# A change to a kernel

A Trainium2 kernel in raw Bass. Each change is traced through the code before it is run; then its result is given, and at the end why.

## The inputs

From the reference program:

~~~python
D_MODEL = 2048
BATCH = 1
SEQ = 512
DEPTH = 1
CTX_LEN = 256
GRID_W = 64
D_MIX = D_MODEL
D_GDN = D_MIX // 2
D_RWKV = D_MIX - D_GDN
GDN_HEAD = 128
GDN_HEADS = D_GDN // GDN_HEAD
RWKV_HEAD = 64
RWKV_HEADS = D_RWKV // RWKV_HEAD
CONV_K = 5
CHUNK = 64
LORA_W = 96
LORA_A = 96
EPS = 1e-6
GN_EPS = 64e-5
GDN_COLS = 4 * D_GDN + 4 * GDN_HEADS
RWKV_SHIFT_COLS = 3 * D_RWKV + 2 * LORA_W + 2 * LORA_A
RWKV_COLS = RWKV_SHIFT_COLS + D_RWKV
IN_COLS = GDN_COLS + RWKV_COLS
_first_inputs = first_inputs
_narrow_inputs = first_inputs
D_MIX_2 = D_MODEL
HEAD_DIM = 64
D_ATTN = D_MIX_2 // 2
D_CONV = D_MIX_2 - D_ATTN
N_Q_HEADS = D_ATTN // HEAD_DIM
N_KV_HEADS = 4
GQA_GROUP = N_Q_HEADS // N_KV_HEADS
D_KV = N_KV_HEADS * HEAD_DIM
WINDOW = 128
BLOCK = 128
CONV_WIDTH = 31
CONV_GROUPS = D_CONV // HEAD_DIM
N_BUCKETS = 32
MAX_DISTANCE = 128
LN_EPS = 1e-5
ALPHA = (2.0 * DEPTH) ** 0.25
BETA = (8.0 * DEPTH) ** -0.25
D_IN = sum(SPLIT_SIZES)
_first_inputs_2 = second_inputs
def setup_inputs(seed=0):
    out = dict(first_inputs(seed))
    for name, value in second_inputs(seed + 1).items():
        if name != "x":
            out[name + "_2"] = value
    return out
def setup_inputs(seed=0):
    import zlib
    import numpy as np
    out = dict(_drawn_inputs(seed))
    spreads = {}
    factors = {'sinks_2': 2.88, 'conv_b_2': 8.0}
    for name, (base, spread) in spreads.items():
        noise = np.random.default_rng([zlib.crc32(name.encode()), seed]).standard_normal(out[name].shape)
        drawn = base * np.exp(spread * noise) if base else spread * noise
        out[name] = jnp.asarray(drawn.astype(out[name].dtype))
    for name, factor in factors.items():
        out[name] = (out[name] * factor).astype(out[name].dtype)
    return out
~~~

## The kernel

This version passes the check below. Parts that the changes do not touch are left out, as marked.

~~~python
import math
from contextlib import ExitStack
import concourse.bass as bass
from concourse import mybir
F32 = mybir.dt.float32
F32R = mybir.dt.float32r
ALU = mybir.AluOpType
ACT = mybir.ActivationFunctionType
AX_X = mybir.AxisListType.X
P = 128
D = 2048
KT = D // P
LAT, CTX = 512, 256
TOK = LAT + CTX
GH = 8
PAIRS = 8
# ... lines 17 to 20 left out
UN = 6
# ... lines 22 to 37 left out
def program(nc, io, out):
    ctx = ExitStack()
    with ctx:
        def sb(name, shape, dtype=F32, scope=ctx):
            return scope.enter_context(nc.sbuf_tensor(name, shape, dtype))
        def pb(name, shape):
            return ctx.enter_context(nc.psum_tensor(name, shape, F32))
        def sem(name):
            return ctx.enter_context(nc.semaphore(name))
# ... lines 47 to 49 left out
        gate = sb("gate", [P, KT])
        gc = sb("gc", [P, GH, 6, UN])
        RP = sb("RP", [P, PAIRS, R_NPAR])
        mod2 = sb("mod2", [P, 48])
        csk = sb("csk", [P, 3 * KT])
# ... lines 55 to 57 left out
        first, work = ctx.enter_context(ExitStack()), ctx.enter_context(ExitStack())
        hT = mixers.enter_context(nc.sbuf_tensor("hT", [P, KT, TOK], F32, side="right"))
        ring = sb("ring", [P, RING, HK, P], scope=first)
        arena = sb("arena", [P, io["arena"]], scope=first)
# ... lines 62 to 66 left out
        C = io["cst_at"]
        ident = cst[:, C["ident"]:C["ident"] + P]
        ones = cst[:, C["ones"]:C["ones"] + P]
# ... lines 70 to 77 left out
        def pr(name, n=1, k=0):
            return par[:, Q[name] + k:Q[name] + k + n]
        gate_rows = nc.dram_tensor("gate_rows", [3, 2, GH, GT], F32, kind="Internal").ap()
# ... lines 81 to 83 left out
        ydram = nc.dram_tensor("ydram", [16, P, LAT], F32, kind="Internal").ap()
# ... lines 85 to 87 left out
        at = [0]
        def carve(*shape):
            n = 1
            for s in shape:
                n *= s
            v = env["arena"][:, at[0]:at[0] + n]
            at[0] += n
            assert at[0] <= env["arena"].shape[1], at[0]
            if len(shape) == 1:
                return v
            names = "abcd"[:len(shape)]
            return v.rearrange("p (" + " ".join(names) + ") -> p " + " ".join(names),
                               **{k: s for k, s in zip(names[1:], shape[1:])})
        S = {}
# ... lines 102 to 104 left out
        ga_d = nc.dram_tensor("ga_d", [GH, P, 3 * TOK + LAT], F32, kind="Internal").ap()
        gv_d = nc.dram_tensor("gv_d", [GH, P, TOK], F32, kind="Internal").ap()
        gs_d = nc.dram_tensor("gs_d", [GH, P, GS_N], F32, kind="Internal").ap()
        nr_d = nc.dram_tensor("nr_d", [GH, 10, P], F32, kind="Internal").ap()
        rk_d = nc.dram_tensor("rk_d", [PAIRS, 2, 3, P, 2, UN, 64], F32, kind="Internal").ap()
        rx_d = nc.dram_tensor("rx_d", [PAIRS, 2, P, 2, UN, 64], F32, kind="Internal").ap()
        rv_d = nc.dram_tensor("rv_d", [PAIRS, 2, P, 2, UN, 64], F32, kind="Internal").ap()
        re_d = nc.dram_tensor("re_d", [PAIRS, 2, P, 2, UN], F32, kind="Internal").ap()
        rb_d = nc.dram_tensor("rb_d", [PAIRS, P, LAT], F32, kind="Internal").ap()
        rz_d = nc.dram_tensor("rz_d", [PAIRS, P, LAT], F32, kind="Internal").ap()
# ... lines 115 to 122 left out
                env["arena"] = sb("arena_b", [P, GATES], scope=gates_work)
# ... lines 124 to 129 left out
                env["arena"] = sb("arena_p", [P, WORK], scope=halves_of_h)
            if prefixes == "rg":
                halves_of_h.close()
                env["arena"] = sb("arena_r", [P, CORE], scope=work)
# ... lines 134 to 140 left out
                env["arena"] = sb("arena2", [P, io["arena"] - KT * LAT - 4 * HK * P])
# ... lines 142 to 147 left out
def phase_mod(nc, e):
    io, hT, par, cst, gate, mod2, carve, pr = (e[k] for k in ("io", "hT", "par", "cst", "gate", "mod2", "carve", "pr"))
    S, pj, xu, tp8, ones, ident, rows = (e[k] for k in ("S", "pj", "xu", "tp8", "ones", "ident", "rows"))
# ... lines 151 to 272 left out
            dve.tensor_tensor(mod[:], modc[:, 0:32, 0:2], pr("b_ada", 64).rearrange("p (n s) -> p n s", s=2), ALU.add).then_inc(S["a_d"], 1)
# ... lines 274 to 285 left out
def phase_gates(nc, e):
    io, hT, carve, S, pj, rows = (e[k] for k in ("io", "hT", "carve", "S", "pj", "rows"))
# ... lines 288 to 307 left out
    with nc.Block() as block:
# ... lines 309 to 356 left out
        def _(dve):
# ... lines 358 to 383 left out
            for d in range(2):
                first = 15 if d else 0
# ... lines 386 to 428 left out
def delta_core(nc, e, free):
    io, S, xu, tp, pjl, pjc, ident, ones, lmask, incl, pr = (
# ... lines 431 to 437 left out
        at, view = [0], free[name]
        def carve(*shape):
            n = 1
            for s in shape:
                n *= s
            at[0] += n
            assert at[0] <= view.shape[1], (name, at[0], view.shape[1])
            return shaped(view[:, at[0] - n:at[0]], *shape) if len(shape) > 1 else view[:, at[0] - n:at[0]]
        return carve
    soon, carve, last = carver("soon"), carver("then"), carver("last")
    A = soon(3 * TOK + LAT)
    k_a, KB, q_a = A[:, 0:TOK], shaped(A[:, TOK:3 * TOK], 2, TOK), A[:, 3 * TOK:3 * TOK + LAT]
    G = shaped(free["G"], 2, TOK)
    ET = shaped(free["ET"], 2, UN, P)
# ... lines 452 to 455 left out
    T = carve(2, UN, P)
# ... lines 457 to 459 left out
    KL = [carve(2, UN, P) for _ in range(2)]
# ... lines 461 to 471 left out
    gate, mod2, acc = e["gate"], e["mod2"], e["arena"][:, CORE - 16 * 512:].rearrange("p (g c) -> p g c", c=512)
    shares = pjc[:, 0:64]
    NT, NX = 8, 6
    def size(l):
        return 8 << l
    def delta_sync(sp):
        def load_a(a):
            if a:
                sp.wait_ge(S["g_mt"], a)
                sp.wait_ge(S["g_d"], a)
            sp.dma_start(A, ga_d[a]).then_inc(S["g_la"], 16)
            for d in range(2):
                sp.dma_start(G[:, d, 0:LAT], gate_rows[0, d, a, 0:LAT].partition_broadcast(P)).then_inc(S["g_lg"], 16)
                sp.dma_start(G[:, d, LAT:TOK], gate_rows[0, d, a, GC:GT].partition_broadcast(P)).then_inc(S["g_lg"], 16)
# ... lines 486 to 531 left out
    def delta_tensor(pe):
# ... lines 533 to 590 left out
        def scan(m):
# ... lines 592 to 594 left out
            for j in range(UN):
# ... lines 596 to 603 left out
                for d in range(2):
                    u = G_ORDER[d][j]
                    if j == 0:
                        pe.wait_ge(S["g_tt"], m * NT + NT - 1 + d)
# ... lines 608 to 616 left out
                if j >= 2:
                    if j > 2:
                        pe.wait_ge(S["g_o"], m * 8 + 2 * (j - 2))
                    elif m:
# ... lines 621 to 627 left out
        def rest(heads_out):
            for n in range(18):
                start(1, n)
# ... lines 631 to 644 stand in the diff
        def start(a, n):
            if n == 0:
                act.wait_ge(S["g_d"], a + 1)
                act.activation(ET[:], ET[:], ACT.Relu, scale=-1.0).then_inc(S["g_e"], 1)
                act.wait_ge(S["g_e"], 2 * a + 1)
                act.activation(ET[:], ET[:], ACT.Exp, scale=-1.0)
                act.activation(tail[a % 3][:], tail[a % 3][:], ACT.Exp).then_inc(S["g_e"], 1)
        def invert(b, n):
            if n in G_TURN:
                l = G_TURN.index(n)
                s = size(l)
                for d in range(2):
                    act.wait_ge(S["g_tr"], b * NT + l * 2 + d + 1)
                    o, i = (halves(TT[b % 2][:, d], s, 1 - d), halves(tp[:, d], s, 1 - d)) if l else (T[:, d], tp[:, d])
                    act.activation(o, i, ACT.Copy).then_inc(S["g_tt"], 1)
        def norm(m, n):
# ... lines 661 to 663 left out
            elif n == 2:
# ... lines 665 to 697 left out
    def delta_vector(dve):
# ... lines 699 to 738 left out
        def invert(b, n):
# ... lines 740 to 758 left out
            elif n in (G_VALUES, G_KEYS):
                w = n - G_VALUES
                dve.wait_ge(S["g_vk"], 2 * b + w + 1)
                for d in range(2):
                    dst, c = (KL[b % 2][:, d], tail[b % 3][:, d]) if w else (bV[b % 2][:, d], gc[:, b, 2 + d])
# ... lines 764 to 817 left out
        def rest(heads_out):
            dve.memset(eps[:], 1e-6).then_inc(S["g_v0"], 1)
            for n in range(18):
                if n in OUT_DVE:
                    heads_out(OUT_DVE.index(n))
                invert(0, n) if n < 3 else None
                start(1, n)
# ... lines 825 to 837 stand in the diff
def stream(sp, e, src, half, tiles, start=0):
    ring, w_loaded, w_used = e["ring"], e["w_loaded"], e["w_used"]
    with sp.Fori(start, tiles // 2) as i:
# ... lines 841 to 845 left out
def split_weights(pool, e, done, loaded, first, halves_n):
    S, ring, w_loaded, w_used = (e[k] for k in ("S", "ring", "w_loaded", "w_used"))
    hi, lo = e["parts"]
    one = e["ones"][:, 0:1].to_broadcast([P, HK * P])
    with pool.Fori(0, halves_n // RING) as i:
        for s in range(RING):
# ... lines 852 to 854 left out
            pool.wait_ge(S[done], DONE + first + i * RING + s - 1)
            pool.tensor_tensor(h, w, one, ALU.mult).then_inc(S[done + "h"], 1)
            pool.wait_ge(S[done + "h"], first + i * RING + s + 1)
            pool.tensor_tensor(l, w, h.bitcast(F32), ALU.subtract).then_inc(w_used, 1)
def column_tile(pe, e, done, lat, ready, each=None):
    S, high, low, w_used = (e[k] for k in ("S", "high", "low", "w_used"))
    w_high, w_low = e["parts"]
    for hf in range(2):
        pe.wait_ge(w_used, ready + hf)
        wh, wl = w_high[:, hf], w_low[:, hf]
        for k in range(HK):
# ... lines 866 to 869 left out
            ah, al = high[:, kk], low[:, kk]
            pe.matmul(lat, wh[:, c], ah, start=kk == 0, stop=False)
            pe.matmul(lat, wh[:, c], al, start=False, stop=False)
# ... lines 873 to 884 stand in the diff
        eng.dma_start(e["lb_d"][:, g].rearrange("u (i j) -> i u j", j=16),
                      LT[s].rearrange("p d u t -> p (d u) t")[:, :, at:at + 16]).then_inc(S[q + "_h1"], 16)
def blocks_in(sp, e, S, q, a, LBr, LB):
    sp.wait_ge(S[q + "_h1"], 128 * a + 128)
    for d, dst in enumerate((LBr[0:48], LB[64:112])):
        sp.dma_start(dst, e["lb_d"][6 * d:6 * d + 6].rearrange("u g c -> (u g) c")).then_inc(S[q + "_h2"], 16)
# ... lines 891 to 905 left out
def begin_blocks(dve, S, q, a, ZB, first):
    if not first:
# ... lines 908 to 934 left out
def half_tile(pe, e, lat, ctxp, s, hf):
    high, low, wh, wl = (e[k] for k in ("high", "low", "wh", "wl"))
    for k in range(HK):
        kk = hf * HK + k
        for n, (w, a) in enumerate(((wh, high), (wh, low), (wl, high))):
            first, final = kk == 0 and n == 0, kk == KT - 1 and n == 2
# ... lines 941 to 945 left out
    S = e["S"]
# ... lines 947 to 951 left out
    S = e["S"]
# ... lines 953 to 968 left out
def phase_proj(nc, e):
    io, carve, S, pj, xu, tp8, blk, istk, rst, RP, pr = (
        e[k] for k in ("io", "carve", "S", "pj", "xu", "tp8", "blk", "istk", "rst", "RP", "pr"))
    C, cst, unused = (e[k] for k in ("C", "cst", "unused"))
    rk_d, rx_d, rv_d, re_d, rb_d, rz_d = (e[k] for k in ("rk_d", "rx_d", "rv_d", "re_d", "rb_d", "rz_d"))
# ... lines 974 to 1002 left out
    gate_rows, nr_d, ga_d, gv_d, gs_d, ones, ident = (
# ... lines 1004 to 1018 left out
    with nc.Block() as block:
# ... lines 1020 to 1140 left out
                    half_tile(pe, e, lats[b][:, 0:LAT], ctxs[b][:, 0:CTX] if ctx else None, 2 * b + hf, hf).then_inc(S["p_done"], 1)
# ... lines 1142 to 1218 left out
        def _(act):
# ... lines 1220 to 1229 left out
            def scaled(h, j):
                src, dst = raws[j], mixed[j]
# ... lines 1232 to 1406 left out
        def _(dve):
# ... lines 1408 to 1437 left out
                dve.tensor_tensor(sg, cs, sg, ALU.subtract).then_inc(S["p_cs"], 1)
# ... lines 1439 to 1453 left out
                dve.tensor_tensor(gi[:, 0:LAT], r, gi[:, 0:LAT], ALU.mult).then_inc(S["p_x"], 1)
# ... lines 1455 to 1529 left out
                dve.scalar_tensor_tensor(kds, r, prm(i, R_RK), kds, ALU.mult, ALU.mult).then_inc(S["p_rk"], 1)
# ... lines 1531 to 1536 left out
                dve.tensor_tensor(kds, v[:, 0:LAT], up[0][:, 0:LAT], ALU.mult).then_inc(S["p_bv"], 1)
# ... lines 1538 to 1562 left out
            for j in range(4):
                x = (raw_k, raw_v)[j % 2]
                weights(2 * j + 4)
                dve.wait_ge(S["p_ev"], j + 1)
                link(dve.tensor_scalar(lora[part, j], x[part], lc[part, j, 0:1], None, ALU.mult))
                shift(dve, lora[:, j], x, lc[:, j], 6, part)
                shift(dve, lora[:, j], x, lc[:, j], 4, part).then_inc(S["p_mix"], 1)
# ... lines 1570 to 1575 left out
            mixes(0, 1, "p_kr")
            weights(16)
            mixes(0, 2, "p_mv")
# ... lines 1579 to 1583 left out
            dve.wait_ge(S["p_mix"], 4)
            dve.wait_ge(S["p_split"], 2 * TILES)
OUT_DVE, OUT_ACT, OUT_AT = (0, 2, 4, 9), (0, 2, 4, 11), 7
def phase_rwkv(nc, e):
    io, carve, S, pj, xu, tp8, istk, RP = (
        e[k] for k in ("io", "carve", "S", "pj", "xu", "tp8", "istk", "RP"))
    rk_d, rx_d, rv_d, re_d, rb_d, rz_d, ydram, unused = (
# ... lines 1591 to 1600 stand in the diff
    RX, MB, MC = ([carve(2, NL[hh], 64) for hh in range(2)] for _ in range(3))
    eg = [carve(2, UN) for _ in range(2)]
    Xs = carve(2, UN, 32)
    e["at"][0] = max(e["at"][0], at_set + 19800)
    at_out = e["at"][0]
    Oc, osq = carve(8, 64), carve(8, 64)
# ... lines 1607 to 1615 stand in the diff
    incl64, strict64 = (bmask[:, 12 + q * 128:140 + q * 128].rearrange("p (d t) -> p d t", d=2) for q in range(2))
    rp = carve(R_NPAR)
    mean, rstd = carve(8), carve(8)
    eps = carve(1)
    arena = e["arena"]
    free = dict(Z=Z, LBr=LBr, LB=LB, ZBr=ZBr, ZB=ZB, tm=tm, bmask=bmask[:, 0:8], soon=soon, G=G, LT=delta_LT, ET=ET,
                then=arena[:, at_set:at_out], last=arena[:, at_out:at_kept])
    delta_sync, delta_tensor, delta_scalar, delta_vector = delta_core(nc, e, free)
    csk, acc = e["csk"], e["arena"][:, CORE - 16 * 512:].rearrange("p (g c) -> p g c", c=512)
# ... lines 1625 to 1629 left out
    HEADS = (slice(0, 64), slice(64, 128))
    MERGE = 3
    NT, NX = 2 * MERGE, 2 * MERGE - 2
# ... lines 1633 to 1637 left out
    def slot(hh, j, d):
        return r_slots(d, hh).index(chunk(hh, j, d))
    def lmask64(level, d):
        at = 12 + 2 * 2 * 64 + ((level - 4) * 2 + d) * 32
        return bmask[:, at:at + 32]
    def load_set(eng, a, there):
        i, hh = a // 2, a % 2
        eng.dma_start(RX[hh][:].rearrange("p d u t -> p d (u t)"), rx_d[i, hh, :, :, 0:NL[hh]].rearrange("p d u t -> p d (u t)")).then_inc(there, 16)
        eng.dma_start(KX[hh][:].rearrange("p d u t -> p (d u t)"), rk_d[i, hh, 0].rearrange("p d u t -> p (d u t)")).then_inc(there, 16)
        eng.dma_start(V[hh][:].rearrange("p d u t -> p (d u t)"), rv_d[i, hh].rearrange("p d u t -> p (d u t)")).then_inc(there, 16)
        eng.dma_start(eg[hh][:].rearrange("p d u -> p (d u)"), re_d[i, hh].rearrange("p d u -> p (d u)")).then_inc(there, 16)
    def set_there(eng, a):
        if a:
            eng.wait_ge(S["r_lp"], a * SET)
        else:
            eng.wait_ge(S["r_ls"], SET)
# ... lines 1654 to 1657 left out
    with nc.Block() as block:
        @block.gpsimd
        def _(pool):
            for n, name in enumerate(("r_y", "r_st")):
                pool.memset(unused[:, n:n + 1], 0.0).then_inc(S[name], 1)
            def weights(x):
                pool.dma_start(late[:, x % LATE], io["w_ada"][8 + x // 16, :, x % 16]).then_inc(S[f"r_lw{x % LATE}"], 16)
            for x in range(LATE):
                weights(x)
# ... lines 1667 to 1680 stand in the diff
        @block.sync
# ... lines 1682 to 1690 stand in the diff
                sp.dma_start(z[:], rz_d[i]).then_inc(S["r_lb"], 16)
            def blocks_there(a):
                sp.wait_ge(S["r_pa"], a * 2 + 2)
                blocks_out(sp, e, S, "r", a, LT[a % 2], range(4))
                blocks_in(sp, e, S, "r", a, LBr, LB)
            def blocks_back(a):
                inverse_out(sp, e, S, "r", a, ZBr, ZB)
# ... lines 1698 to 1711 stand in the diff
        @block.tensor
        def _(pe):
            delta_start, delta_rest = delta_tensor(pe)
            def done(last, sem):
                for ins in last:
# ... lines 1717 to 1726 stand in the diff
                if name == "BT":
# ... lines 1728 to 1745 stand in the diff
                                          start=True, stop=True) for hs in HEADS]
# ... lines 1747 to 1754 stand in the diff
                        last = [pe.matmul(o[hs, d, u], T[hs, d, u] if l else TT[a % 2][hs, d, u], istk[hs], start=True, stop=True)
                                for hs in HEADS]
# ... lines 1757 to 1766 stand in the diff
                        last = [pe.matmul(o[hs, d, u], LT[a % 2][hs, d, u], T[hs, d, u], start=True, stop=True) for hs in HEADS]
                    done(last, "r_x")
            def right(a, l):
                o = bank(a, f"right{l}")
                for d in range(2):
                    pe.wait_ge(S["r_xs"], a * NX + (l - 1) * 2 + d + 1)
                    for u in range(UN):
# ... lines 1774 to 1786 stand in the diff
                    right(a, R_RIGHT.index(n) + 1)
            def scan(i, hh, fill):
                m = i * 2 + hh
                O = outs[i % 2]
                for j in range(UN):
                    at = [(d, chunk(hh, j, d), slot(hh, j, d)) for d in range(2)]
                    if j == 0:
                        set_there(pe, m)
                        pe.wait_ge(S["r_tt"], m * NT + NT)
                    for d, c, u in at:
                        for hs in HEADS:
                            pe.matmul(W_[hs, d], LC[hh][hs, d, u], V[hh][hs, d, u], start=d == 0, stop=False, skip_group_check=True)
                    pe.wait_ge(S["r_s"], states_by(m, j))
                    for d, c, u in at:
                        last = [pe.matmul(W_[hs, d], KX[hh][hs, d, u], St[hs, d], start=False, stop=True, skip_group_check=True) for hs in HEADS]
                    done(last, "r_w")
                    for d, c, u in at:
                        for hs in HEADS:
                            pe.matmul(DS_[hs, d], CT[hh][hs, d, u], V[hh][hs, d, u], start=d == 0, stop=False, skip_group_check=True)
                    for d, c, u in at:
                        for hs in HEADS:
                            pe.matmul(DS_[hs, d], istk[hs], St[hs, d], start=False, stop=False, skip_group_check=True)
                    for d, c, u in at:
                        if c < 8:
                            begins = hh == 0 and j == 4 and d == 0
                            if begins and i >= 2:
                                pe.wait_ge(S["r_y"], i)
# ... lines 1814 to 1833 left out
            def heads_out(i):
                pe.wait_ge(S["r_yx"], i + 1)
                for c in range(8):
                    last = [pe.matmul(outs[i % 2][hs, c], Oc[hs, c], istk[hs], start=True, stop=True) for hs in HEADS]
                done(last, "r_yt")
            def pair(i, more, first=False):
                def fill0(n):
                    prepare(i * 2 + 1, n)
                    if n == OUT_AT and not first:
# ... lines 1843 to 1850 left out
            products(0)
# ... lines 1852 to 1855 left out
                pair(i, True)
            pair(PAIRS - 1, False)
            delta_rest(lambda: heads_out(PAIRS - 1))
# ... lines 1859 to 1881 stand in the diff
                    for d in range(2):
# ... lines 1883 to 1888 stand in the diff
                    act.wait_ge(S["r_w"], m * 12 + 2 * j + 2)
                    if j:
                        act.wait_ge(S["r_sa"], m * 12 + 2 * j)
                    act.activation(W[:], W_, ACT.Copy, scale=-1.0).then_inc(S["r_wc"], 1)
                    if j == 0 and m + 1 < 2 * PAIRS:
                        load_set(act, m + 1, S["r_lp"])
                    for n in range(3 * j, 3 * j + 3):
                        fill(n)
            def heads_out(i, n):
                if n == 0:
                    act.wait_ge(S["r_oc"], i + 1)
                    act.activation(osq[:].rearrange("p c t -> p (c t)"), Oc[:].rearrange("p c t -> p (c t)"), ACT.Square).then_inc(S["r_sq"], 1)
                elif n == 1:
                    act.wait_ge(S["r_vr"], i + 1)
                    act.activation(rstd[:], rstd[:], ACT.Sqrt, bias=eps[:], scale=1.0 / 64).then_inc(S["r_sd"], 1)
                elif n == 2:
                    act.wait_ge(S["r_lb"], i * 32 + 32)
                    act.activation(zs[:], z[:], ACT.Sigmoid).then_inc(S["r_zs"], 1)
                else:
                    act.wait_ge(S["r_y"], 1 + i + 1)
                    act.dma_start(ydram[i + 8], ybuf[:]).then_inc(S["r_st"], 16)
            def pair(i, more, first=False):
# ... lines 1911 to 1930 left out
        def _(dve):
            delta_start, delta_rest = delta_vector(dve)
            n_ = [0]
            def link(ins):
                n_[0] += 1
                ins.then_inc(S["r_v"], 1)
                dve.wait_ge(S["r_v"], n_[0])
            dve.memset(eps[:], 64e-5).then_inc(S["r_v0"], 1)
            dve.memset(LB, 0.0).then_inc(S["r_v0"], 1)
            dve.wait_ge(S["r_v0"], 2)
            dve.wait_ge(S["r_b16"], 16)
            def group(a, name, n):
                hh, o = a % 2, bank(a, name)
                dve.wait_ge(S["r_q"], a * 6 + 2 * n + 2)
                dst, mask, nu = {"LC": (LC, strict64, UN), "MB": (MB, incl64, NL[hh]), "MC": (MC, incl64, NL[hh])}[name]
                dve.tensor_tensor(dst[hh][:], o[:, :, 0:nu], mask.unsqueeze(2).to_broadcast([P, 2, nu, 64]), ALU.mult).then_inc(S["r_pd"], 1)
            def spread(a):
                dve.wait_ge(S["r_h4"], 64 * a + 64)
                dve.tensor_tensor(TT[a % 2][:].rearrange("p d u (b j) -> p (d u) b j", j=16),
                                  Z[:].rearrange("p d u j -> p (d u) j").unsqueeze(2).to_broadcast([P, 2 * UN, 4, 16]),
                                  bmask[:, 8:12].unsqueeze(1).unsqueeze(3).to_broadcast([P, 2 * UN, 4, 16]), ALU.mult).then_inc(S["r_t"], 2)
            def blocks(a, n):
                if n == R_TURNED:
                    begin_blocks(dve, S, "r", a, ZB, a == 0)
                    blocks_turn(dve, S, "r", a, LBr, LB)
                for k in R_STEPS.get(n, ()):
                    step_blocks(dve, S, "r", a, k, LB, ZB, tm)
# ... lines 1958 to 1968 stand in the diff
                    for d in range(2):
                        dve.wait_ge(S["r_x"], a * 2 * NX + (l - 1) * 4 + 2 * d + 2)
                        mk = lmask64(l + 3, d).rearrange("p (n b) -> p n b", b=b).unsqueeze(1).to_broadcast([P, UN, 32 // b, b])
                        dve.tensor_tensor(Xs[:, d].rearrange("p u (n b) -> p u n b", b=b), halves(o[:, d], b, d), mk, ALU.mult).then_inc(S["r_xs"], 1)
                if n in R_RIGHT:
                    l = R_RIGHT.index(n) + 1
                    b, o = 8 << l, bank(a, f"right{l}")
                    for d in range(2):
                        dve.wait_ge(S["r_u"], a * 2 * NX + (l - 1) * 4 + 2 * d + 2)
                        v = halves(T[:, d], b, d)
                        dve.tensor_tensor(v, v, o[:, d, :, 0:32].rearrange("p u (n b) -> p u n b", b=b), ALU.add).then_inc(S["r_t"], 1)
            def scan(i, hh, fill):
                m = i * 2 + hh
                egs = eg[hh][:].rearrange("p d u -> p (d u)")
                for j in range(UN):
# ... lines 1984 to 1987 left out
                    dve.wait_ge(S["r_sa"], m * 12 + 2 * j + 2)
                    dve.tensor_copy(SA[j % 2][:], SA_).then_inc(S["r_sac"], 1)
                    fill(3 * j + 1)
                    dve.wait_ge(S["r_ds"], m * 12 + 2 * j + 2)
                    dve.tensor_tensor(St[:], DS_, egs[:, u0:u1 + 1:u1 - u0].unsqueeze(2).to_broadcast([P, 2, 64]), ALU.mult).then_inc(S["r_s"], 1)
                    fill(3 * j + 2)
            def heads_out(i, n):
                O, yT = outs[i % 2], outs[i % 2].rearrange("p c t -> p (c t)")
                if n == 0:
                    dve.wait_ge(S["r_o"], outs_by(2 * i + 1))
# ... lines 1998 to 2000 left out
                    dve.tensor_tensor(Oc[:], O, mean.unsqueeze(2).to_broadcast([P, 8, 64]), ALU.subtract).then_inc(S["r_oc"], 1)
                elif n == 1:
                    dve.wait_ge(S["r_sq"], i + 1)
                    dve.tensor_reduce(rstd[:], osq[:], AX_X, ALU.add).then_inc(S["r_vr"], 1)
                elif n == 2:
                    dve.wait_ge(S["r_sd"], i + 1)
                    link(dve.reciprocal(rstd[:], rstd[:]))
                    dve.tensor_tensor(Oc[:], Oc[:], rstd.unsqueeze(2).to_broadcast([P, 8, 64]), ALU.mult).then_inc(S["r_yx"], 1)
                    dve.wait_ge(S["r_zs"], i + 1)
                    link(dve.tensor_tensor(z[:], z[:], zs[:], ALU.mult))
                else:
                    dve.wait_ge(S["r_yt"], 2 * i + 2)
                    link(dve.scalar_tensor_tensor(bv[:], yT, rp[:, R_GG:R_GG + 1], bv[:], ALU.mult, ALU.add))
                    dve.wait_ge(S["r_st"], 1 + i * 16)
                    dve.scalar_tensor_tensor(ybuf[:], bv[:], rp[:, R_GB:R_GB + 1], z[:], ALU.add, ALU.mult).then_inc(S["r_y"], 1)
            def pair(i, more, first=False):
# ... lines 2017 to 2025 stand in the diff
                def fill1(n):
                    if more:
                        prepare(i * 2 + 2, n)
                        blocks(i * 2 + 3, n)
                    else:
                        delta_start(0, n)
                if i:
                    dve.wait_ge(S["r_s"], i * 13)
                dve.memset(St[:], 0.0).then_inc(S["r_s"], 1)
                scan(i, 0, fill0)
                scan(i, 1, fill1)
            for n in range(18):
# ... lines 2038 to 2043 stand in the diff
            pair(PAIRS - 1, False)
            delta_rest(lambda n: heads_out(PAIRS - 1, n))
def phase_out(nc, e):
    io, carve, S, pj, gate, mod2, pr, ones = (e[k] for k in ("io", "carve", "S", "pj", "gate", "mod2", "pr", "ones"))
# ... lines 2048 to 2170 left out
def phase_two(nc, e):
    io, ring, carve, S, pj, xu, tp8, pr, ones, ident, mod2, out = (
# ... lines 2173 to 2217 left out
    with nc.Block() as block:
# ... lines 2219 to 2262 left out
        def _(pe):
# ... lines 2264 to 2269 left out
            for i in range(4):
# ... lines 2271 to 2276 left out
                def scores(h):
                    if h >= 2:
                        pe.wait_ge(S["n_at"], i * 2 + h // 2)
                    hs = slice(64 * (h % 2), 64 * (h % 2) + 64)
# ... lines 2281 to 2293 left out
                def values(h):
# ... lines 2295 to 2297 left out
                    hs = slice(64 * (h % 2), 64 * (h % 2) + 64)
# ... lines 2299 to 2378 left out
        def _(act):
# ... lines 2380 to 2403 left out
            for i in range(4):
# ... lines 2405 to 2425 left out
                T = 8 * i
# ... lines 2427 to 2512 left out
        def _(dve):
# ... lines 2514 to 2539 left out
            def unit(u):
# ... lines 2541 to 2556 left out
            def gate(i, j):
# ... lines 2558 to 2640 left out
            for t in range(EARLY):
                dve.wait_ge(S["n_done"], DONE + A + 4 * BODY + 16 + EARLY + t + 1)
                dve.scalar_tensor_tensor(X[:, t], early[t], mod2[:, 32 + t:33 + t], X[:, t], ALU.mult, ALU.add).then_inc(S["z_r"], 1)
# ... lines 2644 to 2649 left out
            with dve.Fori(2, KT // 2) as i:
                for t in range(2):
                    dve.wait_ge(S["n_done"], DONE + A + 4 * BODY + 16 + i * RING + 2 * t + 2)
                    x = X[:, bass.ds(i * 2 + t, 1)].rearrange("p a t -> p (a t)")
                    dve.scalar_tensor_tensor(x, banks[t], mod2[:, bass.ds(i * 2 + t + 32, 1)], x, ALU.mult, ALU.add).then_inc(S["z_r"], 1)
# ... lines 2655 to 2659 left out
PHASES = [(phase_mod, "a"), (phase_gates, "b"), (phase_proj, "pq"), (phase_rwkv, "rg"),
          (phase_out, "o"), (phase_two, "nz")]
SEMS = """a_par a_cst a_rows a_zero a_add a_x a_sig a_sq a_ss a_eps a_rt a_scl a_xn a_h a_hc a_cs a_mc a_d a_used a_row a_turn a_w0 a_w1 a_w2 a_w3 a_w4 a_w5 a_w6 a_w7
# ... lines 2663 to 2669 stand in the diff
def constants():
    import numpy as np
    cols, at, n = [], {}, 0
# ... lines 2673 to 2675 left out
        at[name] = n
# ... lines 2677 to 2680 left out
    add("ones", np.ones((P, P)))
# ... lines 2682 to 2822 left out
WORK, CORE = 14608, 49440
DV_R = 19
~~~

## The check

Each version is built for the chip and then run in the instruction-level simulator with its race detector on. The run must end, and the outputs must be finite and agree with the reference within bounds. A version can fail by a data race, a semaphore race, a deadlock, NaN or inf, wrong values, a read of memory that it has not written, or a refusal by the build. The simulator fills memory that was never written with NaN and refuses most reads of bytes that still belong to an earlier tile.

## Change 1, to the kernel above

~~~diff
--- before.py
+++ after.py
@@ -631,14 +631,13 @@
                 invert(0, n)
                 if n == OUT_AT:
                     heads_out()
-                if 1 < n:
-                    if n == 2:
-                        pe.wait_ge(S["r_lu"], 256)
-                    for q in range(4 * n - 8, 4 * n - 4):
-                        last = pe.matmul(shares[:, q:q + 1], acc[:, q // 4, q % 4 * P:q % 4 * P + P], ones[:, 0:1], start=True, stop=True)
-            last.then_inc(S["g_sh"], 1)
             for m in range(GH):
                 scan(m)
+            for q in range(64):
+                if q % 4 == 0:
+                    pe.wait_ge(S["r_lu"], 4 * q + 16)
+                last = pe.matmul(shares[:, q:q + 1], acc[:, q // 4, q % 4 * P:q % 4 * P + P], ones[:, 0:1], start=True, stop=True)
+            last.then_inc(S["g_sh"], 1)
             norm(GH - 1, 1)
         return start, rest
     def delta_scalar(act):
@@ -825,13 +824,13 @@
                 invert(0, n) if n >= 3 else None
             dve.wait_ge(S["r_st"], 1 + 16 * PAIRS)
             start(2, 0)
-            dve.wait_ge(S["g_sh"], 1)
-            dve.tensor_tensor(gate[:], shares[:, 0:KT], pr("b_ada", 96).rearrange("p (n s) -> p n s", s=2)[:, 32:48, 0], ALU.add)
-            dve.tensor_tensor(mod2[:], shares[:, KT:64], pr("b_ada2", 48), ALU.add).then_inc(S["g_md"], 1)
             for m in range(GH):
                 scan(m)
             for n in range(4, 6):
                 norm(GH - 1, n)
+            dve.wait_ge(S["g_sh"], 1)
+            dve.tensor_tensor(gate[:], shares[:, 0:KT], pr("b_ada", 96).rearrange("p (n s) -> p n s", s=2)[:, 32:48, 0], ALU.add)
+            dve.tensor_tensor(mod2[:], shares[:, KT:64], pr("b_ada2", 48), ALU.add).then_inc(S["g_md"], 1)
             dve.wait_ge(S["g_md"], 1)
         return start, rest
     return delta_sync, delta_tensor, delta_scalar, delta_vector
@@ -873,12 +872,12 @@
             last = pe.matmul(lat, wl[:, c], ah, start=False, stop=kk == KT - 1)
         last.then_inc(S[done], 1)
 STEPS = 15
-LATE = 4
-R_STEPS = {12: range(0, 3), 13: range(3, 6), 14: range(6, 9), 15: range(9, 12), 16: range(12, 15)}
-R_BT, R_CT, R_LC, R_MB, R_MC, R_SPREAD, R_NEXT, R_TURNED, R_DONE = 0, 2, 1, 3, 4, 4, 8, 12, 17
-R_TURN, R_LEFT, R_RIGHT = (5, 9, 12), (6, 10), (7, 11)
+LATE = 3
+R_STEPS = {5: range(0, 2), 6: range(2, 4), 7: range(4, 6), 8: range(6, 8), 9: range(8, 10), 11: range(10, 13), 12: range(13, 15)}
+R_SPREAD, R_BT, R_NEXT, R_LC, R_CT, R_MB, R_MC, R_TURNED, R_DONE = 0, 0, 1, 2, 4, 6, 9, 5, 12
+R_TURN, R_LEFT, R_RIGHT = (1, 7, 11), (3, 8), (5, 10)
 R_ORDER_OF = {name: n for n, name in enumerate(
-    ("BT", "LC", "CT", "MB", "MC", "turn0", "left1", "right1", "next", "turn1", "left2", "right2", "turn2"))}
+    ("BT", "turn0", "next", "LC", "left1", "CT", "right1", "MB", "turn1", "left2", "MC", "right2", "turn2"))}
 def blocks_out(eng, e, S, q, a, LT, of):
     for g in of:
         s, at = slice(16 * g, 16 * g + 16), 16 * g % LT.shape[3]
@@ -1591,10 +1590,10 @@
         e[k] for k in ("rk_d", "rx_d", "rv_d", "re_d", "rb_d", "rz_d", "ydram", "unused"))
     NL = [r_lat(0), r_lat(1)]
     unit = 2 * UN * P
-    soon, G, delta_LT = carve(3 * unit), carve(unit), carve(unit)
-    at_key = e["at"][0]
-    KA, BX, CX, T = (carve(2, UN, 64) for _ in range(4))
-    ET = e["arena"][:, at_key:at_key + unit]
+    KA, BX, CX = ([carve(2, UN, 64) for _ in range(2)] for _ in range(3))
+    soon = e["arena"][:, 0:3 * unit]
+    G, delta_LT, ET = carve(unit), carve(unit), carve(unit)
+    T = carve(2, UN, 64)
     LT = [carve(2, UN, 64) for _ in range(2)]
     at_set = e["at"][0]
     KX, V, BT, CT, LC, TT = ([carve(2, UN, 64) for _ in range(2)] for _ in range(6))
@@ -1607,9 +1606,9 @@
     z, zs, bv, ybuf = carve(LAT), carve(LAT), carve(LAT), carve(LAT)
     W, St = carve(2, 64), carve(2, 64)
     SA = [carve(2, 64) for _ in range(2)]
-    late = carve(LATE, 512)
     e["at"][0] = max(e["at"][0], at_out + 6200)
     at_kept = e["at"][0]
+    late = carve(LATE, 512)
     Z = carve(2, UN, 16)
     LBr, LB, ZBr, ZB, tm = (carve(256) for _ in range(5))
     bmask = carve(12 + 2 * 2 * 64 + 2 * 2 * 32)
@@ -1667,14 +1666,14 @@
             for x in range(256):
                 m, k = x // 16, x % 16
                 which = 0 if m < 4 else 2
-                c, a = csk[:, 3 * k + which:3 * k + which + 1], acc[:, m]
+                c, a, w = csk[:, 3 * k + which:3 * k + which + 1], acc[:, m], late[:, x % LATE]
                 pool.wait_ge(S[f"r_lw{x % LATE}"], x // LATE * 16 + 16)
                 if k == 0:
-                    pool.tensor_scalar(a, late[:, x % LATE], c, None, ALU.mult).then_inc(S["r_lu"], 1)
+                    pool.tensor_scalar(a, w, c, None, ALU.mult).then_inc(S["r_lu"], 1)
                 else:
-                    pool.tensor_scalar(late[:, x % LATE], late[:, x % LATE], c, None, ALU.mult).then_inc(S["r_l2"], 1)
+                    pool.tensor_scalar(w, w, c, None, ALU.mult).then_inc(S["r_l2"], 1)
                     pool.wait_ge(S["r_l2"], x - m)
-                    pool.tensor_tensor(a, late[:, x % LATE], a, ALU.add).then_inc(S["r_lu"], 1)
+                    pool.tensor_tensor(a, w, a, ALU.add).then_inc(S["r_lu"], 1)
                 pool.wait_ge(S["r_lu"], x + 1)
                 if x + LATE < 256:
                     weights(x + LATE)
@@ -1682,9 +1681,9 @@
         def _(sp):
             def load_a(a, of=(0, 1, 2)):
                 for q in of:
-                    dst = (KA, BX, CX)[q]
+                    dst = (KA, BX, CX)[q][a % 2]
                     sp.dma_start(dst[:].rearrange("p d u t -> p (d u t)"),
-                                 rk_d[a // 2, a % 2, q].rearrange("p d u t -> p (d u t)")).then_inc(S["r_la"], 16)
+                                 rk_d[a // 2, a % 2, q].rearrange("p d u t -> p (d u t)")).then_inc(S[("r_la", "r_lc")[a % 2]], 16)
             def load_rest(i):
                 sp.wait_ge(S["r_y"], 1 + i)
                 sp.dma_start(bv[:], rb_d[i]).then_inc(S["r_lb"], 16)
@@ -1698,14 +1697,16 @@
                 inverse_in(sp, e, S, "r", a, Z)
             load_a(0, (0, 1))
             sp.dma_start(bmask, io["base16"]).then_inc(S["r_b16"], 16)
+            load_a(1)
             blocks_there(0)
             blocks_back(0)
             for a in range(1, 2 * PAIRS):
+                blocks_there(a)
+                if a + 1 < 2 * PAIRS:
+                    sp.wait_ge(S["r_q"], a * 6)
+                    load_a(a + 1)
                 if a % 2 == 0:
                     load_rest(a // 2 - 1)
-                sp.wait_ge(S["r_q"], a * 6)
-                load_a(a)
-                blocks_there(a)
                 blocks_back(a)
             load_rest(PAIRS - 1)
             delta_sync(sp)
@@ -1717,10 +1718,12 @@
                     ins.then_inc(S[sem], 1)
             def products(a):
                 o = bank(a - 1, "next")
-                pe.wait_ge(S["r_la"], a * 48 + 48)
+                if a:
+                    pe.wait_ge(S["r_pe"], a * 2 - 1)
+                pe.wait_ge(S[("r_la", "r_lc")[a % 2]], a // 2 * 48 + 48)
                 for d in range(2):
                     for u in range(UN):
-                        last = [pe.matmul(o[hs, d, u], BX[hs, d, u], KA[hs, d, u], start=True, stop=True) for hs in HEADS]
+                        last = [pe.matmul(o[hs, d, u], BX[a % 2][hs, d, u], KA[a % 2][hs, d, u], start=True, stop=True) for hs in HEADS]
                     done(last, "r_p")
             def group(a, name):
                 hh, o = a % 2, bank(a, name)
@@ -1728,18 +1731,15 @@
                     if a:
                         pe.wait_ge(S["r_t"], a * NT)
                 elif name == "LC":
-                    if a:
-                        pe.wait_ge(S["r_tt"], a * NT)
-                    else:
-                        pe.wait_ge(S["r_pa"], 2)
+                    pe.wait_ge(S["r_tt"], a * NT + 2)
                 elif name == "CT":
-                    pe.wait_ge(S["r_pe"], a * 2 + 1)
+                    pe.wait_ge(S["r_pd"], a * 3 + 1)
                 elif name == "MB":
-                    pe.wait_ge(S["r_pd"], a * 3 + 1)
+                    pe.wait_ge(S["r_pe"], a * 2 + 2)
                     set_there(pe, a)
                 else:
-                    pe.wait_ge(S["r_pe"], a * 2 + 2)
-                left, right = {"BT": (BX, None), "CT": (CX, None), "LC": (CX, KA), "MB": (BX, RX[hh]), "MC": (CX, RX[hh])}[name]
+                    pe.wait_ge(S["r_tt"], a * NT + 4)
+                left, right = {"BT": (BX[hh], None), "CT": (CX[hh], None), "LC": (CX[hh], KA[hh]), "MB": (BX[hh], RX[hh]), "MC": (CX[hh], RX[hh])}[name]
                 for d in range(2):
                     for u in range(NL[hh] if name in ("MB", "MC") else UN):
                         last = [pe.matmul(o[hs, d, u], left[hs, d, u], istk[hs] if right is None else right[hs, d, u],
@@ -1747,8 +1747,12 @@
                 done(last, "r_p" if right is None else "r_q")
             def turn_back(a, l):
                 o = bank(a, f"turn{l}")
-                if l == 0:
-                    pe.wait_ge(S["r_pd"], a * 3 + 2)
+                if l == 0 and a:
+                    pe.wait_ge(S["r_tt"], a * NT)
+                elif l == 0:
+                    pe.wait_ge(S["r_pa"], 2)
+                elif l == 2:
+                    pe.wait_ge(S["r_pd"], a * 3 + 3)
                 for d in range(2):
                     pe.wait_ge(S["r_t"], a * NT + l * 2 + d + 1)
                     for u in range(UN):
@@ -1757,10 +1761,12 @@
                     done(last, "r_tr")
             def left(a, l):
                 o = bank(a, f"left{l}")
-                if l == 1:
-                    pe.wait_ge(S["r_pd"], a * 3 + 3)
+                if l == 2:
+                    pe.wait_ge(S["r_pd"], a * 3 + 2)
                 elif a + 1 < 2 * PAIRS:
                     pe.wait_ge(S["r_pa"], (a + 1) * 2 + 2)
+                else:
+                    pe.wait_ge(S["r_pe"], a * 2 + 1)
                 for d in range(2):
                     pe.wait_ge(S["r_tt"], a * NT + (l - 1) * 2 + d + 1)
                     for u in range(UN):
@@ -1774,13 +1780,15 @@
                         last = [pe.matmul(o[hs, d, u, 0:32], TT[a % 2][hs, d, u], Xs[hs, d, u], start=True, stop=True) for hs in HEADS]
                     done(last, "r_u")
             def prepare(a, n):
-                for at, name in ((R_BT, "BT"), (R_LC, "LC"), (R_CT, "CT"), (R_MB, "MB"), (R_MC, "MC")):
+                if n == R_BT:
+                    group(a, "BT")
+                if n in R_TURN:
+                    turn_back(a, R_TURN.index(n))
+                if n == R_NEXT and a + 1 < 2 * PAIRS:
+                    products(a + 1)
+                for at, name in ((R_LC, "LC"), (R_CT, "CT"), (R_MB, "MB"), (R_MC, "MC")):
                     if n == at:
                         group(a, name)
-                if n == R_NEXT and a + 1 < 2 * PAIRS:
-                    products(a + 1)
-                if n in R_TURN:
-                    turn_back(a, R_TURN.index(n))
                 if n in R_LEFT:
                     left(a, R_LEFT.index(n) + 1)
                 if n in R_RIGHT:
@@ -1859,23 +1867,21 @@
         @block.scalar
         def _(act):
             delta_start, delta_rest = delta_scalar(act)
-            act.dma_start(CX[:].rearrange("p d u t -> p (d u t)"), rk_d[0, 0, 2].rearrange("p d u t -> p (d u t)")).then_inc(S["r_la"], 16)
+            act.dma_start(CX[0][:].rearrange("p d u t -> p (d u t)"), rk_d[0, 0, 2].rearrange("p d u t -> p (d u t)")).then_inc(S["r_la"], 16)
             load_set(act, 0, S["r_ls"])
             act.wait_ge(S["r_v0"], 2)
             def products(a):
                 o = bank(a - 1, "next")
                 for d in range(2):
-                    act.wait_ge(S["r_p"], a * 8 + 2 * d + 2)
+                    act.wait_ge(S["r_p"], a * 8 + 2 * d if a else 2 * d + 2)
                     act.activation(LT[a % 2][:, d], o[:, d], ACT.Copy).then_inc(S["r_pa"], 1)
                 act.wait_ge(S["r_pa"], a * 2 + 2)
                 blocks_out(act, e, S, "r", a, LT[a % 2], range(4, 8))
             def prepare(a, n):
                 if n in (R_BT, R_CT):
                     dst, name = (BT, "BT") if n == R_BT else (CT, "CT")
-                    act.wait_ge(S["r_p"], a * 8 + (6 if n == R_BT else 8))
+                    act.wait_ge(S["r_p"], a * 8 + (6 if n == R_BT else 12 if a + 1 < 2 * PAIRS else 8))
                     act.activation(dst[a % 2][:], bank(a, name), ACT.Copy).then_inc(S["r_pe"], 1)
-                if n == R_NEXT and a + 1 < 2 * PAIRS:
-                    products(a + 1)
                 if n in R_TURN:
                     l = R_TURN.index(n)
                     o, b = bank(a, f"turn{l}"), 8 << l
@@ -1883,6 +1889,8 @@
                         act.wait_ge(S["r_tr"], a * 2 * NT + l * 4 + 2 * d + 2)
                         t, s = (halves(TT[a % 2][:, d], b, 1 - d), halves(o[:, d], b, 1 - d)) if l else (T[:, d], o[:, d])
                         act.activation(t, s, ACT.Copy).then_inc(S["r_tt"], 1)
+                if n == R_NEXT and a + 1 < 2 * PAIRS:
+                    products(a + 1)
             def scan(i, hh, fill):
                 m = i * 2 + hh
                 for j in range(UN):
@@ -1958,11 +1966,11 @@
                 if n == R_DONE:
                     inverse_turn(dve, S, "r", a, ZBr, ZB)
             def prepare(a, n):
+                if n == R_SPREAD:
+                    spread(a)
                 for q, (at, name) in enumerate(((R_LC, "LC"), (R_MB, "MB"), (R_MC, "MC"))):
                     if n == at:
                         group(a, name, q)
-                if n == R_SPREAD:
-                    spread(a)
                 if n in R_LEFT:
                     l = R_LEFT.index(n) + 1
                     b, o = 8 << l, bank(a, f"left{l}")
@@ -2017,9 +2025,6 @@
                 def fill0(n):
                     if n in OUT_DVE and not first:
                         heads_out(i - 1, OUT_DVE.index(n))
-                    if first and n < 3:
-                        for q in range(R_TURNED + 2 * n, R_TURNED + 2 * n + 2):
-                            blocks(1, q)
                     prepare(i * 2 + 1, n)
                     if more:
                         blocks(i * 2 + 2, n)
@@ -2038,6 +2043,7 @@
                 blocks(0, n)
             for n in range(18):
                 prepare(0, n)
+                blocks(1, n)
             pair(0, True, True)
             for i in range(1, PAIRS - 1):
                 pair(i, True)
@@ -2663,7 +2669,7 @@
 b_h b_l b_z b_w b_out b_scan b_x b_p b_tr b_ea b_y b_v b_gc b_ex b_eg
 g_b16 g_d g_ds g_e g_la g_lc g_lg g_lt g_ltc g_lv g_m g_mt g_mtc g_o g_oo g_rt g_s g_sa g_sac g_sh g_md g_sq g_ss g_st g_t g_tr g_tt g_u g_v g_v0 g_vk g_vkc g_w g_wc g_x g_xs g_y g_z g_h1 g_h2 g_h3 g_h4 g_fl g_fb g_zm
 q_conv q_nc q_nl q_ns q_pre q_ps q_rc q_rows q_rw q_sig q_silu q_sq q_ss q_st q_v0 q_vs q_zs q_zz q_tr
-p_bs p_bv p_bz p_cs p_done p_ev p_ex p_hi p_ka p_kr p_lo p_lw p_mix p_mv p_out p_pre p_rk p_rt p_sg p_split p_sq p_ss p_th p_v p_v0 p_vc p_vs p_vt p_vx p_w0 p_w1 p_x p_zs r_b16 r_ds r_la r_lb r_ls r_lp r_m r_o r_oc r_p r_pa r_pe r_q r_s r_sa r_sac r_sd r_sq r_st r_t r_tr r_tt r_u r_v r_v0 r_vr r_w r_wc r_x r_xs r_y r_yt r_yx r_z r_zero r_zs r_lu r_l2 r_lw0 r_lw1 r_lw2 r_lw3 r_h1 r_h2 r_h3 r_h4 r_fl r_fb r_zm r_pd
+p_bs p_bv p_bz p_cs p_done p_ev p_ex p_hi p_ka p_kr p_lo p_lw p_mix p_mv p_out p_pre p_rk p_rt p_sg p_split p_sq p_ss p_th p_v p_v0 p_vc p_vs p_vt p_vx p_w0 p_w1 p_x p_zs r_b16 r_ds r_la r_lc r_lb r_ls r_lp r_m r_o r_oc r_p r_pa r_pe r_q r_s r_sa r_sac r_sd r_sq r_st r_t r_tr r_tt r_u r_v r_v0 r_vr r_w r_wc r_x r_xs r_y r_yt r_yx r_z r_zero r_zs r_lu r_l2 r_lw0 r_lw1 r_lw2 r_lw3 r_h1 r_h2 r_h3 r_h4 r_fl r_fb r_zm r_pd
 o_y0 o_y1 o_y2 o_y3 o_y4 o_y5 o_y6 o_y7 o_w o_x o_xx o_r o_ss o_sq o_v o_rt o_n o_h o_b o_bd o_bm o_done o_doneh o_yh o_yl o_hh o_hl
 n_done n_doneh n_hi n_vt n_ysh n_ysl n_xa n_xs n_pw n_kv n_dup n_ev n_at n_sc n_p n_tr n_pt n_pv n_y n_ks n_cv n_m n_x n_u n_v0 n_v
 z_g z_gm z_xs z_s z_sq z_ss z_u z_y z_r z_c z_rt z_n z_i z_m z_rr z_o z_st""".split()
~~~

### Trace

1. Hunks in order.
- Delta PE `rest`: the 64 `shares` matmuls (PSUM `pjc[:, 0:64]`) move behind all `scan(m)`. The `r_lu` wait becomes `4 * q + 16`.
- Delta DVE `rest`: the `g_sh` wait and the `gate`/`mod2` adds move behind scans and norms.
- Constants: `LATE` 3, new `R_*` turns, new `R_ORDER_OF`.
- Carving: `KA`, `BX`, `CX` doubled, under `soon`; `G`, `delta_LT`, `ET` separate; `late` behind `at_kept`.
- Pool: alias `w` only.
- SP: loads by parity on `r_la`/`r_lc`, new loop order.
- PE: new waits in `products`, `group`, `turn_back`, `left`; new order in `prepare`.
- ACT: `r_p` counts, `products` behind the turn.
- DVE: `spread` first, `blocks(1, n)` beside `prepare(0, n)`.
- `SEMS`: `r_lc` added.

2. Does `4 * q + 16` cover `acc[:, q // 4]`? For q=0 it is 16, and m=0 ends at x=15 (`r_lu`=16). For q=32 it is 144, and m=8 ends at x=143. For q=60 it is 256. It matches.

3. Can the DVE adds deadlock at the end? PE's shares wait only on Pool, then raise `g_sh`. DVE's norms 4 and 5 come before the `g_sh` wait and may need PE's `norm(GH - 1, 1)`, which does not wait on `g_md` in any printed line. No cycle is printed.

4. Is `pjc[:, 0:64]` free after `scan(7)`? The bank map of the delta scan and norms is left out. If DVE's last read of a scan result lay there, nothing printed would hold PE back. If `norm(GH - 1, 1)` wrote there, the shares would be lost. This remains open.

5. `late` with three slots: x=0,3,6 use slot 0, and the wait is `x // 3 * 16 + 16` = 16, 32, 48. The refill `weights(x + 3)` follows `wait_ge(S["r_lu"], x + 1)`. `r_l2` at x=17, m=1 needs 16; x=1..15 give 15 and x=17 one more. It holds.

6. Space. unit = 1536. Six sets of 768 give 4608 = 3*unit. `G`, `delta_LT`, `ET` reach 9216, `T` 9984, `LT` 11520 = `at_set`. The next mark is at least 31320 and `at_kept` at least 37520. Then `late` 1536, `Z` 192, five of 256, `bmask` 396 and 17 small columns give 40941 + R_NPAR. `acc` starts at 49440-8192 = 41248, so 307 columns remain for R_NPAR, and `RP` holds eight such sets as small parameters. It fits, if the carve starts at 0 as `soon = arena[:, 0:3 * unit]` assumes; the reset is left out. `then` keeps 19800 and `last` 6200.

7. `r_p` counts. products(0): 4; BT(0): 6; products(1): 8, 10; CT(0): 12. ACT waits 4, 6, `8+2d` = 8, 10, then 12. For a=1, BT 14, products(2) 16, 18, CT 20 = 8+12. For a=15, CT(14) left 124, BT 126, CT 128 = 120+8. All agree. `r_q` still goes LC, MB, MC.

8. PSUM reuse, with two alternating areas by 13a+k, as the old waits imply (`bank` itself is left out). Each writer needs its second predecessor read out:
- turn0 (1): products, `r_pa` 2, or turn2(a-1), `r_tt` a*NT.
- next (2): BT, `r_pe` 2(a+1)-1 = 2a+1.
- LC (3): turn0, `r_tt` +2.
- left1 (4): next, `r_pa`; at a=15 there is no next, and BT is covered by `r_pe` 31.
- CT (5): LC, `r_pd` 3a+1.
- right1 (6): left1, by `r_xs`.
- MB (7): CT, `r_pe` 2a+2.
- turn1 (8): right1, by `r_t` per d.
- left2 (9): MB, `r_pd` 3a+2.
- MC (10): turn1, `r_tt` +4.
- right2 (11): left2, by `r_xs`.
- turn2 (12): MC, `r_pd` 3a+3.
- BT(a+1): right2, `r_t` (a+1)*NT.
The issue order by n (0,1,1,2,3,4,5,6,7,8,9,10,11) is this order.

9. Loads. Even sets raise `r_la` by 48 (CX[0] of set 0 from ACT), odd ones `r_lc`. PE's `a // 2 * 48 + 48` asks the full count: 48, 48, 96. Set a+1 overwrites slot (a-1)%2 after `r_q` >= a*6, thus after MC(a-1). CT, LC, MB and BT of a-1 precede it on PE; the Trainium skill's TensorE page says matmuls complete in program order.

10. `LT[(a+1)%2]` and `lb_d`: may ACT's `products(a + 1)` run before SP reads `lb_d` for a? ACT now does turn0(a) first; its `r_tr` follows `spread(a)`, which waits `r_h4` 64a+64, past `blocks_in(a)`. So `r_h1` does not mix sets. The old readers of `LT`, left2(a-1), precede products(a+1) on PE.

11. `spread(a)` at n=0 writes `TT[a % 2]` earlier than before. The last reader is scan(a-2)'s SA matmul; DVE waited `r_sa` up to j=5 of that scan before its copy. Closed. `Z`: `inverse_in(a+1)` follows `inverse_turn` at n=12, after `spread(a)` at n=0. `MB`, `MC`, `LC` for scan m: turn2 waits `r_pd` 3a+3 and MB waits `r_pe` 2a+2, so the scan's `r_tt` wait covers them.

12. Steps: 0-2, 2-4, 4-6, 6-8, 8-10, 10-13, 13-15 give 15, with turned at 5 and done at 12, after the steps. Sets: 0 before; 1 beside prepare(0); pair i gives 2i+2 and 2i+3; pair 6 gives 15. None is doubled or missing.

13. Deadlock. SP at a: `blocks_there(a)` needs products(a) (n=1 of prepare(a-1)); then MC(a-1) (n=9); for a=4, `r_y` 2 from heads_out(0) at n=9 of pair 1, where DVE is in prepare(3); then `blocks(4, 12)`. All precede `spread(4)`. DVE at n=5 needs `blocks_in(a+1)`, and SP goes there straight after `blocks_back(a)`. PE's heads_out at 7 precedes DVE's at 9. MB at n=6 needs `load_set`, issued by ACT at j=0. Nothing circles.

14. `soon` now lies under live inputs. SP's delta `load_a(0)` skips the waits under `if a:` and writes `A`, columns 0 to 2816: KA[0], KA[1], BX[0], and BX[1] up to 2816. Last readers there are LC(15) at n=2 and MB(15) at n=6. SP first passes `load_rest(7)`, `r_y` >= 8, raised by DVE's heads_out(6) at n=9, after DVE waited MB(15)'s `r_q` 94. So it is ordered. CX[1] (3840-4608) is read by MC(15) at n=9, which that does not cover; `A` does not reach it. The other `soon` pieces are left out. `delta_start(0, n)` runs in fill1, after prepare(15).

15. Weighing: counts, bank order, DMA slots and step tables close on printed lines. The riskiest new access is the DMA of `A` over `BX[1]`, closed by `sp.wait_ge(S["r_y"], 1 + i)` at i=7 together with DVE's MB wait. The open places are `pjc` after the scans and any unseen early load into `soon` past column 3840; either would be a race first. The forecast is a pass.

Verdict before the run: it passes the check (chance of passing: 72 in 100).

### Result

The version passed the check. It also gave the right result on a Trainium2 chip.

## Why change 1 passed

A near version failed with a semaphore race:

~~~text
SemaphoreRace: PE (I-9760) waits for semaphore $153 r_la >= 48, which can be met by SP (I-9143) (incremented it to 16), Activation (I-20664) (incremented it to 32), SP (I-9144) (incremented it to 48) and also by SP (I-9146) (incremented it to 64), SP (I-9147) (incremented it to 80), SP (I-9148) (incremented it to 96): on hardware the wait may pass after either.
~~~

From that version to this one (the hunks that bear on the fault; one other is left out):

~~~diff
--- before.py
+++ after.py
@@ -1684,5 +1684,5 @@
                     dst = (KA, BX, CX)[q][a % 2]
                     sp.dma_start(dst[:].rearrange("p d u t -> p (d u t)"),
-                                 rk_d[a // 2, a % 2, q].rearrange("p d u t -> p (d u t)")).then_inc(S["r_la"], 16)
+                                 rk_d[a // 2, a % 2, q].rearrange("p d u t -> p (d u t)")).then_inc(S[("r_la", "r_lc")[a % 2]], 16)
             def load_rest(i):
                 sp.wait_ge(S["r_y"], 1 + i)
@@ -1721,5 +1721,5 @@
                 if a:
                     pe.wait_ge(S["r_pe"], a * 2 - 1)
-                pe.wait_ge(S["r_la"], a * 48 + 48)
+                pe.wait_ge(S[("r_la", "r_lc")[a % 2]], a // 2 * 48 + 48)
                 for d in range(2):
                     for u in range(UN):
@@ -2670,5 +2670,5 @@
 g_b16 g_d g_ds g_e g_la g_lc g_lg g_lt g_ltc g_lv g_m g_mt g_mtc g_o g_oo g_rt g_s g_sa g_sac g_sh g_md g_sq g_ss g_st g_t g_tr g_tt g_u g_v g_v0 g_vk g_vkc g_w g_wc g_x g_xs g_y g_z g_h1 g_h2 g_h3 g_h4 g_fl g_fb g_zm
 q_conv q_nc q_nl q_ns q_pre q_ps q_rc q_rows q_rw q_sig q_silu q_sq q_ss q_st q_v0 q_vs q_zs q_zz q_tr
-p_bs p_bv p_bz p_cs p_done p_ev p_ex p_hi p_ka p_kr p_lo p_lw p_mix p_mv p_out p_pre p_rk p_rt p_sg p_split p_sq p_ss p_th p_v p_v0 p_vc p_vs p_vt p_vx p_w0 p_w1 p_x p_zs r_b16 r_ds r_la r_lb r_ls r_lp r_m r_o r_oc r_p r_pa r_pe r_q r_s r_sa r_sac r_sd r_sq r_st r_t r_tr r_tt r_u r_v r_v0 r_vr r_w r_wc r_x r_xs r_y r_yt r_yx r_z r_zero r_zs r_lu r_l2 r_lw0 r_lw1 r_lw2 r_lw3 r_h1 r_h2 r_h3 r_h4 r_fl r_fb r_zm r_pd
+p_bs p_bv p_bz p_cs p_done p_ev p_ex p_hi p_ka p_kr p_lo p_lw p_mix p_mv p_out p_pre p_rk p_rt p_sg p_split p_sq p_ss p_th p_v p_v0 p_vc p_vs p_vt p_vx p_w0 p_w1 p_x p_zs r_b16 r_ds r_la r_lc r_lb r_ls r_lp r_m r_o r_oc r_p r_pa r_pe r_q r_s r_sa r_sac r_sd r_sq r_st r_t r_tr r_tt r_u r_v r_v0 r_vr r_w r_wc r_x r_xs r_y r_yt r_yx r_z r_zero r_zs r_lu r_l2 r_lw0 r_lw1 r_lw2 r_lw3 r_h1 r_h2 r_h3 r_h4 r_fl r_fb r_zm r_pd
 o_y0 o_y1 o_y2 o_y3 o_y4 o_y5 o_y6 o_y7 o_w o_x o_xx o_r o_ss o_sq o_v o_rt o_n o_h o_b o_bd o_bm o_done o_doneh o_yh o_yl o_hh o_hl
 n_done n_doneh n_hi n_vt n_ysh n_ysl n_xa n_xs n_pw n_kv n_dup n_ev n_at n_sc n_p n_tr n_pt n_pv n_y n_ks n_cv n_m n_x n_u n_v0 n_v
~~~

The easiest place to break was the loading of two sets at once. SP now issues `load_a(0, (0, 1))` and then `load_a(1)` before PE has taken set 0, while ACT loads `CX[0]`.

In the near version all of these raised `r_la`. PE's wait for 48 should mean the two SP loads and ACT's one of set 0. Set 1's three loads raise the same count (64, 80 and 96 in the message's order), so some of them could fill it while part of set 0 was missing. The message names this set: SP I-9143 and I-9144, Activation I-20664, and also SP I-9146 to I-9148. The rule is in the message, and the Trainium skill's DMA page gives the same one: when DMAs in flight share a semaphore, a wait for less than their full total can pass before the earlier ones have landed.

Here `then_inc(S[("r_la", "r_lc")[a % 2]], 16)` and the matching wait for `a // 2 * 48 + 48` split the sets by parity. Within one parity, `sp.wait_ge(S["r_q"], a * 6)` holds back `load_a(a + 1)` until set a-1's last products are done. PE reaches those only after its wait for set a-1's loads. So set 2 cannot raise `r_la` before the wait for 48 has passed, nor set 3 `r_lc`. Every threshold is the full total issued so far on its semaphore. The same wait protects the reused buffers.

The trace in hindsight. The forecast was right. Step 9 decided it: it has the parity split, the full counts 48, 48, 96 and the `r_q` gate. It used the gate only for the overwritten slot, and did not say that the gate also keeps set a+1's increments away from the wait for set a-1, or that one shared semaphore would race.

Steps 4, 6, 8 and 14 rested on left-out lines: the users of `pjc`, the start of the carve, `bank`, and the other loads into `soon`. The pass of the build and the simulator settles those doubts for the checker: no race or overflow was found there. The chip gave the right result in its run, which does not by itself prove every order.

To carry over. When a change prefetches a second set of DMA loads before the first is consumed, check that no later load can raise the semaphore on which the first set's wait stands before that wait has passed or the increments it counts have all been made, and that each reuse of a parity's semaphore is likewise ordered after the previous wait on it or after the increments which that wait counts.
